# A change to a kernel

A Trainium2 kernel in raw Bass. Each change is traced through the code before it is run; then its result is given, and at the end why.

## The inputs

From the reference program:

~~~python
D_MODEL = 1024
BATCH = 1
SEQ = 256
DEPTH = 1
N_HEADS_ATTN = 8
HEAD_DIM = 64
ATTN_WIDTH = N_HEADS_ATTN * HEAD_DIM
MOBA_BLOCK = 256
MOBA_TOPK = 3
Q_CHUNK = 32
ROPE_THETA = 500000.0
ROT_DIM = HEAD_DIM // 4
CONV_WIDTH = 512
CONV_K = 3
N_BRANCH = 2
IN_COLS = 3 * ATTN_WIDTH + 3 * CONV_WIDTH + N_BRANCH * D_MODEL
N_GROUPS = 4
EXPERTS_PER_GROUP = 8
N_EXPERTS = N_GROUPS * EXPERTS_PER_GROUP
TOPK_IN_GROUP = 2
D_EXPERT = 512
MOE_BLOCK = 128
N_MOD = 6
EPS = 1e-6
PLE_DIM = 256
HG_HEADS = 4
HG_DK = 128
HG_DV = 128
HG_KW = HG_HEADS * HG_DK
HG_VW = HG_HEADS * HG_DV
HG_CHUNK = 64
FOX_HEADS = 8
FOX_DH = 64
FOX_W = FOX_HEADS * FOX_DH
FOX_BLOCK = 128
D_FF = ((-(-8 * D_MODEL // 3) + 255) // 256) * 256
OFF_HG_Q = 0
OFF_HG_F = OFF_HG_Q + HG_KW
OFF_HG_I = OFF_HG_F + HG_KW
OFF_HG_G = OFF_HG_I + HG_VW
OFF_FOX_Q = OFF_HG_G + HG_VW
OFF_FOX_K = OFF_FOX_Q + FOX_W
OFF_FOX_V = OFF_FOX_K + FOX_W
OFF_FOX_F = OFF_FOX_V + FOX_W
OFF_GATE = OFF_FOX_F + FOX_HEADS
def setup_inputs(seed=0):
    out = dict(first_inputs(seed))
    for name, value in second_inputs(seed + 1).items():
        if name != "x":
            out[name + "_2"] = value
    return out
def setup_inputs(seed=0):
    import zlib
    import numpy as np
    out = dict(_drawn_inputs(seed))
    spreads = {}
    factors = {'g_norm1': 4.88,
     'g_norm2': 12.185,
     'g_q': 38.724,
     'g_k': 33.949,
     'conv_b': 37.905,
     'b_rg': 200.0,
     'b_re': 64.0,
     'norm_mix_g_2': 5.412,
     'hg_lb_logits_2': 8.0,
     'hg_onorm_g_2': 31.927,
     'fox_q_norm_g_2': 168.137,
     'fox_k_norm_g_2': 184.277,
     'norm_ffn_g_2': 23.02,
     'norm_ple_g_2': 200.0,
     'p_2': 10.075,
     'w_ple_gate_2': 21.269,
     'w_ple_proj_2': 10.056,
     'fox_f_bias_2': 7.11}
    for name, (base, spread) in spreads.items():
        noise = np.random.default_rng([zlib.crc32(name.encode()), seed]).standard_normal(out[name].shape)
        drawn = base * np.exp(spread * noise) if base else spread * noise
        out[name] = __import__('jax').numpy.asarray(drawn.astype(out[name].dtype))
    for name, factor in factors.items():
        out[name] = (out[name] * factor).astype(out[name].dtype)
    return out
~~~

## The kernel

This version passes the check below. Parts that the changes do not touch are left out, as marked.

~~~python
from contextlib import ExitStack
import concourse.bass as bass
from concourse import mybir
import numpy as np
F32 = mybir.dt.float32
I32 = mybir.dt.int32
F32R = mybir.dt.float32r
ALU = mybir.AluOpType
ACT = mybir.ActivationFunctionType
AX = mybir.AxisListType
P = 128
D = 1024
KD = D // P
T = 256
TT = T // P
HEADS = 8
# ... lines 17 to 20 left out
CT = CW // P
GROUPS = 4
PER_GROUP = 8
EXPERTS = GROUPS * PER_GROUP
ROUTES = GROUPS + EXPERTS
PAIRS = EXPERTS // 2
FE = 512
FT = FE // P
CAP = 64
EXTRA_ROUNDS = T // CAP - 1
DFF = 2816
FFT = DFF // P
HG = 4
# ... lines 34 to 36 left out
COL = 512
SLOTS = 6
SLOT = KD * COL
LEVELS = [64, 32, 16, 8, 4, 2, 1]
SC = 3 * P
C_IDENT = 0
# ... lines 43 to 50 left out
C_IOTA = C_LEVEL + len(LEVELS) * P
# ... lines 52 to 80 left out
    def __init__(self, psum, first, count, order, done, free, released, uncounted=()):
        self.psum, self.first, self.count, self.done, self.free = psum, first, count, done, free
# ... lines 83 to 109 left out
def two_blocks(nc, A, consts, out):
    with ExitStack() as ctx:
        layout = []
        first_view = ExitStack()
        def sb(name, shape, dt=F32):
            layout.append((name, shape, dt))
            return first_view.enter_context(nc.sbuf_tensor(name, shape, dt))
        sems = {}
        def sem(name):
            if name not in sems:
                sems[name] = ctx.enter_context(nc.semaphore(name))
            return sems[name]
        ps = ctx.enter_context(nc.psum_tensor("ps", [P, 8, 512], F32))
# ... lines 123 to 126 left out
        x = sb("x", [P, TT, D])
        hl = sb("hl", [P, KD, T])
        hr = sb("hr", [P, KD, T])
        ya = sb("ya", [P, 2, CT, T])
        arena = sb("arena", [P, 24 * T])
# ... lines 132 to 139 stand in the diff
        wfox = sb("wfox", [P, KD, HEADS])
        br = sb("br", [P, ROUTES])
        gain = sb("gain", [P, 4, DH])
        fbias = sb("fbias", [P, HEADS])
# ... lines 144 to 146 left out
        rs = sb("rs", [P, 10, TT])
# ... lines 148 to 161 left out
        lg = sb("lg", [P, TT, ROUTES])
        r1 = sb("r1", [P, 12, TT])
        flagf = sb("flagf", [1, 2])
        flag = sb("flag", [1, 1], I32)
# ... lines 166 to 171 stand in the diff
        ident = cst[:, C_IDENT:C_IDENT + P]
        ones = cst[:, C_ONES:C_ONES + P]
        causal = cst[:, C_CAUSAL:C_CAUSAL + SC]
        before = cst[:, C_BEFORE:C_BEFORE + P]
        upto = cst[:, C_UPTO:C_UPTO + P]
        iota = cst[:, C_IOTA:C_IOTA + CAP]
# ... lines 178 to 183 left out
        def part(at, tiles):
            return arena[:, at * T:(at + tiles) * T]
        def flat(t, pattern):
            return t.rearrange(pattern)
        qrow = part(0, 4).rearrange("p (t c) -> p t c", t=TT)
        krow = part(4, 4).rearrange("p (t c) -> p t c", t=TT)
        vrow = part(8, 4).rearrange("p (t c) -> p t c", t=TT)
        qT = part(12, 4).rearrange("p (c t) -> p c t", t=T)
# ... lines 192 to 201 stand in the diff
        xnT = gates_flat[:, 0:KD * T].rearrange("p (k t) -> p k t", t=T)
        x1T = hl
        ya_l, ya_r = twin["ya"][:, 0, :, :], twin["ya"][:, 1, :, :]
        yb_l = twin["uy"][:, 0:CT * T].rearrange("p (c t) -> p c t", t=T)
# ... lines 206 to 212 stand in the diff
        sil = part(8, 2)
        hid = part(10, 2)
        hidT = part(12, 2).rearrange("p (f c) -> p f c", f=FT)
        hl_flat, hl_flat_r = (flat(z[:, :, :], "p k t -> p (k t)") for z in (hl, twin["hl"]))
# ... lines 217 to 229 stand in the diff
        qhT = ring[:, SCRATCH, 0:4 * T].rearrange("p (h t) -> p h t", h=HG)
        irow = ring[:, SCRATCH, 4 * T:8 * T].rearrange("p (t c) -> p t c", t=TT)
        yrow = ring[:, SCRATCH, 8 * T:12 * T].rearrange("p (t c) -> p t c", t=TT)
        rsb = ring[:, SCRATCH, 14 * T:15 * T]
# ... lines 234 to 258 left out
        TH = [(t, h) for t in range(TT) for h in range(2)]
# ... lines 260 to 394 left out
        GA, GB, HA, HB = (ps[:, 4 + b, :] for b in range(4))
        chunks, slot_of, arrive_at = {}, {}, {}
        landed, busy = [0] * SLOTS, [None] * SLOTS
# ... lines 398 to 402 left out
        def wide(slot):
            return ring[:, slot, :].rearrange("p (k n) -> p k n", k=KD)
# ... lines 405 to 430 left out
        def weights(name, slot, loads, unit, size=SLOT):
# ... lines 432 to 437 left out
        ROT_NAMES = ("q", "k", "v", "xb", "cg", "bg", "gate0", "gate1", "gate2", "gate3")
        def columns_in(name):
            slot = ROT1[ROT_NAMES.index(name) % 3]
# ... lines 441 to 462 left out
        weights("wo0", 1, [(wide(1), cols(A["w_o"][0], 0))], "wo01")
        weights("wo1", 2, [(wide(2), cols(A["w_o"][0], COL))], "wo11")
        loads1 = list(chunks)
        MOE_SLOT = (4, 3, 0, 5, 1, 2)
# ... lines 467 to 478 stand in the diff
        def slot2():
            return ROT2[(len(split_chunks) - 14) % 3]
        for name in ("fq", "hf", "hq", "fk", "fv", "hi", "hg"):
            weights(name, slot2(), [(wide(slot2()), cols(w_in2, IN2[name]))], name + "1")
# ... lines 483 to 496 left out
        slot = ROT2[(len(split_chunks) - 15) % 3]
        chunk("pproj", slot, [(tall(slot)[:, 0:2, :], rows_of(A["w_ple_proj_2"][0]))], small_after("pp11"))
        DOWN = []
        for n in range(0, FFT, 4):
# ... lines 501 to 503 left out
            last_unit.append(None)
            split_size.append(m * D)
            slot = ROT2[(len(split_chunks) - 15) % 3]
            chunk(f"down{n // 4}", slot, [(tall(slot)[:, 0:m, :], rows_of(wd, n * P, m * P))],
                  (sem("down_chunks"), n // 4 + 1) if n + m < FFT else after("down11"))
# ... lines 509 to 515 stand in the diff
        spare_in = [sem(f"spare_in{s}") for s in range(SLOTS)]
        M = {name: m for m, name in enumerate(split_chunks)}
        def arrived(engine, name):
            engine.wait_ge(chunk_in[slot_of[name]], arrive_at[name])
# ... lines 520 to 536 left out
        def lead_holds(m):
            if m in IN_ARENA:
                return small_after(IN_ARENA[m])
            first = {0: (sem("ada_pairs"), 1), 1: (sem("ada_pairs"), 2), 14: (sem("moe_w3_used"), PAIRS),
                     15: (sem("moe_ys1_done"), PAIRS), M["ple1"]: (sem("down_chunks"), 4)}
# ... lines 542 to 550 left out
        def halves(m):
            size, slot = split_size[m], slot_of[split_chunks[m]]
# ... lines 553 to 569 left out
        expert_w = [A[name][0] for name in ("w1", "w1", "w3", "w3", "w2", "w2")]
        def expert_load(sp_, n, pair, signal):
            w = expert_w[n][bass.ds(2 * pair + n % 2, 1)]
            view = ring[:, MOE_SLOT[n], :]
# ... lines 574 to 581 stand in the diff
        @block.sync
        def _(sp_):
            def load(name):
                if holds[name] is not None:
                    sp_.wait_ge(*holds[name])
                for view, src in chunks[name]:
                    sp_.dma_start(view, src).then_inc(chunk_in[slot_of[name]], 16)
            sp_.dma_start(cst[:, 0:C_FIRST], consts[:, 0:C_FIRST]).then_inc(sem("first_in"), 16)
            for name in loads1:
                load(name)
                if name == "wo0":
                    sp_.wait_ge(*moe_holds[0])
                    expert_load(sp_, 0, 0, chunk_in)
                if name == "g1_1":
                    sp_.dma_start(x[:, :, :], A["x"][0].rearrange("(t p) d -> p t d", p=P)).then_inc(sem("x_in"), 16)
                if name == "g1_3":
                    for n, row in enumerate(("g_q", "g_k", "fox_q_norm_g_2", "fox_k_norm_g_2")):
                        sp_.dma_start(gain[:, n, :], A[row].to_broadcast([P, DH])).then_inc(sem("gain_in"), 16)
                if name == "k":
                    sp_.dma_start(cst[:, C_FIRST:], consts[:, C_FIRST:]).then_inc(sem("cst_in"), 16)
            for n in (1, 2):
# ... lines 603 to 620 stand in the diff
            with sp_.If(more > 0):
                for name in ("w1_used", "w3_used", "ys1_done"):
                    sp_.wait_ge(sem("moe_" + name), PAIRS)
                for n in range(6):
                    expert_load(sp_, n, 0, spare_in)
                with sp_.Fori(1, PAIRS * EXTRA_ROUNDS) as i:
                    e = sp_.snap(i % PAIRS)
                    for n, name in enumerate(MOE_USED):
                        sp_.wait_ge(sem("moe_" + name), i + PAIRS)
                        expert_load(sp_, n, e, spare_in)
                sp_.wait_ge(sem("moe_ys1_done"), PAIRS + PAIRS * EXTRA_ROUNDS)
            for name in loads2:
                load(name)
            for n, (c, t) in enumerate(PLE):
                sp_.wait_ge(sem("out_ready"), n + 1)
                sp_.dma_start(out[0, t * P:(t + 1) * P, c * COL:(c + 1) * COL],
                              x[:, t, c * COL:(c + 1) * COL]).then_inc(sem("out_sent"), 16)
            sp_.wait_ge(sem("out_sent"), 64)
        @block.gpsimd
        def _(pool):
            nc.gpsimd.memset(uT[:, :, 0:2], 0.0).then_inc(sem("pad_ready"), 1)
            def small_loads():
                pool.dma_start(br[:, 0:GROUPS], A["b_rg"].to_broadcast([P, GROUPS])).then_inc(sem("route_in"), 16)
                pool.dma_start(br[:, GROUPS:], A["b_re"].to_broadcast([P, EXPERTS])).then_inc(sem("route_in"), 16)
# ... lines 645 to 654 left out
            def rest_weights(m):
                if len(halves(m)) == 2 and m not in ON_DVE:
                    w, rest, lead = halves(m)[1]
                    pool.wait_ge(sem("w_lead"), lead_done[m + 1])
                    for a in (0, HALF_SLOT // 2):
                        b = a + HALF_SLOT // 2
                        nc.gpsimd.tensor_tensor(rest[:, a:b], w[:, a:b], lead[:, a:b].bitcast(F32),
                                                ALU.subtract).then_inc(sem("w_rest_b"), 1)
            for m in range(M["fq"]):
# ... lines 664 to 670 stand in the diff
                if m == M["pb_b"]:
                    dense.ready(pool, "gate_b31")
                    small.ready(pool, "yt1")
                    pool.dma_start(prows, A["p_2"][0, 0].rearrange("(t p) n -> p t n", p=P)).then_inc(sem("p_in"), 16)
# ... lines 675 to 677 left out
        def _(pe):
            mm = nc.tensor.matmul
# ... lines 680 to 762 left out
            def scores(tag, h):
# ... lines 764 to 767 left out
                if SECOND[tag]:
                    pe.wait_ge(sem("fox_c_ready"), 1)
                    first, second = (fz[:, 0, t * HEADS + h:t * HEADS + h + 1].to_broadcast([P, P]) for t in range(TT))
                    for n, (t, s) in enumerate(((0, 0), (1, 0), (1, 1))):
                        into = o[:, n * P:(n + 1) * P]
# ... lines 773 to 823 left out
            nc.tensor.transpose(o[:, 0:KD], prow[0:KD, :], ident[0:KD, 0:KD]).then_inc(small.done, 1)
# ... lines 825 to 830 left out
            nc.tensor.transpose(o[:, 0:PARAM_N], prow[0:PARAM_N, :], ident[0:PARAM_N, 0:PARAM_N]).then_inc(small.done, 1)
# ... lines 832 to 891 left out
            def logits(t):
                o = small.claim(pe, f"lgt{t}")
                pe.wait_ge(sem("wrs_ready"), KD)
                for k in range(KD):
                    pe.wait_ge(sem("x1T_ready"), 2 * t + k // 4 + 1)
                    last = mm(o[:, 0:ROUTES], lhsT=x1T[:, k, t * P:(t + 1) * P], rhs=wrs[:, k, :], start=k == 0,
                              stop=k == KD - 1)
                last.then_inc(small.done, 1)
            route_transposes(TH[2:3])
# ... lines 901 to 908 stand in the diff
            chosen = rt[:, 0, :, :]
            mm(o[:, 0:32], lhsT=before, rhs=chosen[:, 0, :], start=True, stop=True)
            mm(o[:, 32:64], lhsT=before, rhs=chosen[:, 1, :], start=True, stop=False)
# ... lines 912 to 940 stand in the diff
                for t in range(TT):
                    last = mm(GB[:, T:T + 2], lhsT=S[:, t, :], rhs=wgt[:, t, bass.ds(2 * i + col0, 2)], start=t == 0,
                              stop=t == TT - 1)
                last.then_inc(sem("moe_st_done"), 1)
            def w2_rows(e, f, half, early):
                at = f * D + half * COL
# ... lines 947 to 969 stand in the diff
                        for e in range(2):
                            last = mm(Y[slots_of(e), :], lhsT=hidT[:, f, slots_of(e)],
                                      rhs=w2_rows(e, f, half, early),
                                      start=f == 0, stop=f == FT - 1)
                    last.then_inc(sem(f"moe_ys{half}_done"), 1)
            def combine(i, done):
                pe.wait_ge(sem("moe_st_ready"), 3 * i + 3 * done + 3)
                for half in range(2):
                    pe.wait_ge(sem("moe_ys_ready"), 2 * i + 2 * done + half + 1)
                    cols_ = slice(half * COL, (half + 1) * COL)
                    for t in range(TT):
                        into, stationary = dense.bank(f"moe{2 * t + half}"), ST[:, t * P:(t + 1) * P]
                        mm(into, lhsT=stationary, rhs=ys_l[:, cols_], start=False, stop=False, skip_group_check=True)
                        mm(into, lhsT=stationary, rhs=ys_r[:, cols_], start=False, stop=True,
# ... lines 984 to 1013 stand in the diff
                return sem("norm_rest"), KD * t + k + 1
            def fox_gate_logits():
                o = small.claim(pe, "foxr")
# ... lines 1017 to 1064 left out
            def hgrn_values():
                pe.wait_ge(*small.released["diagb"])
                pe.wait_ge(*rows_ready("hi", 1))
                for t in range(TT):
                    o = small.claim(pe, f"ho{t}")
                    for h in range(HG):
                        into, v = o[:, h * P:(h + 1) * P], irow[:, :, h * P:(h + 1) * P]
# ... lines 1072 to 1080 left out
            for name in UNITS2:
# ... lines 1082 to 1084 left out
                else:
                    at = ATT2_AT.get((name, "mid"))
                    middle = None if at is None else lambda: attention_step("_b", att2[at])
# ... lines 1088 to 1130 left out
            for m in range(FFN_CHUNKS):
                for t in range(TT):
                    middle = None if (m, t) != (0, 0) else lambda: norm_transposes("xf", x3_ready, TH[2:4])
# ... lines 1134 to 1156 left out
            def down_tile(f, t):
                c = f // 4
                m, first = M[f"down{c}"], DOWN[c][0]
# ... lines 1160 to 1182 left out
            for n, (c, t) in enumerate(PLE):
                middle = None if n else lambda: norm_transposes("xp", x4_ready, TH[2:4])
                token_rows(f"ple{c}{t}", f"ple{c}", t, lambda t, k: (sem("norm_rest"), 2 * TT * KD + KD * t + k + 1), middle)
        @block.scalar
        def _(act_):
# ... lines 1188 to 1240 left out
            def merged_leads(tag, t):
                for h in range(2):
                    src = small.ready(act_, f"mt{tag}{t}{h}")
                    af(lead_h[:, 4 * h:4 * h + 4, t * P:(t + 1) * P], src.rearrange("p (k t) -> p k t", t=P),
                       ACT.Copy).then_inc(sem("merged_lead"), 1)
            param_load("c")
            src = small.ready(act_, "cT")
            af(sc_c[:, 0, :], src[:, 0:KD], ACT.Copy).then_inc(sem("c_ready"), 1)
# ... lines 1249 to 1255 left out
            af(pcol[:, :], src[:, 0:PARAM_N], ACT.Copy).then_inc(sem("pcol_ready"), 1)
            act_.wait_ge(sem("lb_sub_ready"), 1)
            af(lbt[:, 2:4, :], lbt[:, 0:2, :], ACT.Exp).then_inc(sem("lb_exp_ready"), 1)
            for t, h in TH:
                src = small.ready(act_, f"xt{t}{h}")
                af(xnT[:, 4 * h:4 * h + 4, t * P:(t + 1) * P], src.rearrange("p (k t) -> p k t", t=P),
                   ACT.Copy).then_inc(sem("xnT_ready"), 1)
            lead_weights(0)
            def modulation_sums(group):
# ... lines 1265 to 1270 left out
                af(ada_acc(group), src, ACT.Copy).then_inc(sem("acc_copied"), 1)
            def modulation_columns(group):
                src = small.ready(act_, f"cols_{group}")
                c = ADA_GROUPS[group][0]
                af(mod[:, 4 * c:4 * c + 16].rearrange("p (c j) -> p c j", c=4),
                   src[:, 0:16].rearrange("p (j c) -> p c j", c=4), ACT.Copy).then_inc(sem("mod_raw"), 1)
            def modulation_row(c):
                src = small.ready(act_, f"ada{c}")
                into = (ga1b if c < 6 else ga2b)[:, (c % 2) * COL:(c % 2 + 1) * COL]
                af(into, src, ACT.Identity, scale=0.5 if c < 6 else 1.0).then_inc(sem("ga_ready"), 1)
# ... lines 1281 to 1287 left out
            for unit in UNITS1:
# ... lines 1289 to 1309 left out
                if unit == "gate00":
                    for n in range(2):
                        act_.wait_ge(sem("yb_ready"), n + 1)
                        af(two_tiles(yb_l, n), two_tiles(ybT, n), ACT.Copy).then_inc(sem("yb_lead"), 1)
# ... lines 1314 to 1319 left out
            def x1_ready(t, h):
                return sem("x1_ready"), 2 * t + h + 1
            def x1_columns(t, h):
                src = small.ready(act_, f"x1t{t}{h}")
# ... lines 1324 to 1330 stand in the diff
            square(0, 1, 1, x1_ready)
            x1_columns(0, 0)
            x1_columns(0, 1)
            square(1, 0, 1, x1_ready)
            x1_columns(1, 0)
# ... lines 1336 to 1347 stand in the diff
                    for k in range(4):
                        af(xs[:, k, :], GA[:, k * P:(k + 1) * P], ACT.Identity, scale=scale2[:, k:k + 1],
                           bias=mod[:, 3 * KD + k:3 * KD + k + 1]).then_inc(sem("moe_xs0_ready"), 1)
# ... lines 1351 to 1360 stand in the diff
                        af(ys_l[:, cols_], ys[:, cols_], ACT.Copy).then_inc(sem("moe_ys_lead"), 1)
                n = PAIRS * rounds
                tokens_out(done + 1)
                with act_.Fori(0, n - 1) as i:
                    one_pair(i, True)
                one_pair(n - 1, False)
            act_.wait_ge(sem("fox_in"), 32)
            af(wf_lead, wfox[:, :, :], ACT.Copy).then_inc(sem("wfox_lead"), 1)
# ... lines 1369 to 1371 left out
            with act_.If(more > 0):
                experts(EXTRA_ROUNDS, PAIRS)
                act_.wait_ge(sem("moe_combined"), 4 * PAIRS * (1 + EXTRA_ROUNDS))
            for t in range(TT):
                act_.wait_ge(sem("moe_combined"), 4 * PAIRS - 3 + t)
                af(x[:, t, 0:COL], dense.bank(f"moe{2 * t}"), ACT.Copy).then_inc(sem("x2_left"), 1)
# ... lines 1378 to 1382 left out
            def decay(n):
                act_.wait_ge(sem("diff_ready"), n + 1)
                af(E[n % 2], E[n % 2], ACT.Exp).then_inc(sem("decay_ready"), 1)
            for unit in UNITS2:
# ... lines 1387 to 1391 left out
                if unit == "fq0":
                    src = small.ready(act_, "foxr")
                    af(fox_rows[0:HEADS, :], src[0:HEADS, 0:T], ACT.Copy).then_inc(sem("fox_rows"), 1)
# ... lines 1395 to 1400 left out
                elif name == "hf":
                    if u == 0:
                        act_.wait_ge(sem("fox_abs_ready"), 1)
                        af(fz[:, 2, :], fz[:, 1, :], ACT.Exp, scale=-1.0).then_inc(sem("fox_exp_ln"), 1)
                    act_.wait_ge(sem("hf_scaled"), u + 1)
                    af(two_tiles(khT, u), two_tiles(khT, u), ACT.Exp, scale=-1.0).then_inc(sem("hf_exp"), 1)
                    if u == 1:
# ... lines 1408 to 1412 left out
                        af(QE[0], khT, ACT.Exp, scale=-1.0).then_inc(sem("sigmoid_ready"), 1)
# ... lines 1414 to 1419 left out
                elif name == "hg":
                    src = dense.ready(act_, unit)
                    af(sg[:, u, :], src, ACT.Tanh, scale=rs[:, 3, u:u + 1]).then_inc(sem("hg_tanh"), 1)
                else:
                    n = int(name[-1])
                    src = dense.ready(act_, unit)
                    af(gates[:, u, n * COL:(n + 1) * COL], src, ACT.Tanh, scale=rs[:, 3, u:u + 1]).then_inc(sem("gates_ready"), 1)
                if unit == "fq1":
                    src = small.ready(act_, "rsb")
                    af(rsb, src[:, 0:T], ACT.Copy).then_inc(sem("rsb_ready"), 1)
# ... lines 1430 to 1507 left out
        def _(dve):
# ... lines 1509 to 1586 left out
            def pair(src):
# ... lines 1588 to 1598 left out
            def gated_b(tag, t, h):
# ... lines 1600 to 1603 left out
                into = merged[:, t, h * COL:(h + 1) * COL]
# ... lines 1605 to 1685 left out
            for n in range(HEADS + 4):
# ... lines 1687 to 1706 left out
                if n in (6, 7):
                    u = n - 6
                    dve.wait_ge(sem("yb_lead"), u + 1)
                    v.tensor_tensor(two_tiles(yb_r, u), two_tiles(ybT, u), two_tiles(yb_l, u).bitcast(F32),
                                    ALU.subtract).then_inc(sem("yb_rest"), 1)
# ... lines 1712 to 1737 left out
            for n, (c, t) in enumerate(WO):
# ... lines 1739 to 1743 left out
                into = x[:, t, c * COL:(c + 1) * COL]
                v.tensor_tensor(into, into, wo_tmp, ALU.add).then_inc(sem("x1_ready"), 1)
# ... lines 1746 to 1769 left out
            v.tensor_tensor(rt[:, 7, :, 0:GROUPS], g, wide_(r1[:, 0, :], GROUPS), ALU.subtract).then_inc(sem("route_sub_ready"), 1)
# ... lines 1771 to 1774 left out
                return a.unsqueeze(3).to_broadcast([P, TT, GROUPS, PER_GROUP])
            link(v.tensor_tensor(by_group(rt[:, 3, :, :]), by_group(e), per_group(gsel), ALU.mult))
            link(v.tensor_tensor(by_group(rt[:, 4, :, :]), by_group(rt[:, 3, :, :]), per_group(rt[:, 2, :, 0:GROUPS]), ALU.add))
            first_max(rt[:, 4, :, :], EXPERTS, r1[:, 2, :], rt[:, 1, :, :], rt[:, 3, :, :], r1[:, 1, :])
# ... lines 1779 to 1785 stand in the diff
                                        rt[:, 0, :, :], ALU.add, ALU.mult))
            def slots_of_round(r):
                link(v.tensor_scalar(rank[:, :, r * EXPERTS:(r + 1) * EXPERTS], rt[:, 5, :, :], -1.0 - CAP * r, None, ALU.add))
            def one_hot(col):
# ... lines 1790 to 1804 stand in the diff
            link(v.tensor_tensor(r1[:, 11, :], r1[:, 10, :], r1[:, 6, :], ALU.mult))
            link(v.tensor_tensor(rt[:, 3, :, :], rt[:, 1, :, :], wide_(r1[:, 10, :], EXPERTS), ALU.mult))
            link(v.tensor_tensor(rt[:, 4, :, :], rt[:, 2, :, :], wide_(r1[:, 11, :], EXPERTS), ALU.mult))
            for r in range(1 + EXTRA_ROUNDS):
# ... lines 1809 to 1812 left out
            def experts(first_round, rounds, done):
                col0 = first_round * EXPERTS
                def tokens_out(count):
                    dve.wait_ge(sem("moe_gather1_done"), count)
                    for j in range(4):
                        k = 4 + j
                        v.tensor_scalar(xs[:, k, :], GB[:, j * P:(j + 1) * P], scale2[:, k:k + 1],
                                        mod[:, 3 * KD + k:3 * KD + k + 1], ALU.mult, ALU.add).then_inc(sem("moe_xs1_ready"), 1)
                def one_pair(i, more_pairs):
                    dve.wait_ge(sem("moe_st_done"), i + done + 1)
                    for e_ in range(2):
                        v.tensor_copy(place_w[e_ * CAP:(e_ + 1) * CAP, :],
                                      GB[e_ * CAP:(e_ + 1) * CAP, T + e_:T + e_ + 1]).then_inc(sem("moe_st_ready"), 1)
                    v.tensor_copy(ST, GB[:, 0:T]).then_inc(sem("moe_st_ready"), 1)
                    if more_pairs:
                        one_hot(2 * i + col0 + 2)
                    dve.wait_ge(sem("moe_sil_ready"), i + done + 1)
                    dve.wait_ge(sem("moe_w3_used"), i + done + 1)
                    v.tensor_tensor(hid, sil, HB, ALU.mult).then_inc(sem("moe_hid_ready"), 1)
                    if more_pairs:
                        tokens_out(i + done + 2)
                    dve.wait_ge(sem("moe_st_ready"), 3 * i + 3 * done + 3)
                    for half, Y in enumerate((HA, HB)):
                        cols_ = slice(half * COL, (half + 1) * COL)
                        dve.wait_ge(sem(f"moe_ys{half}_done"), i + done + 1)
                        v.scalar_tensor_tensor(ys[:, cols_], Y, place_w, ga2b[:, cols_], ALU.mult,
                                               ALU.mult).then_inc(sem("moe_ys_scaled"), 1)
                        dve.wait_ge(sem("moe_ys_lead"), 2 * i + 2 * done + half + 1)
                        v.tensor_tensor(ys_r[:, cols_], ys[:, cols_], ys_l[:, cols_].bitcast(F32),
                                        ALU.subtract).then_inc(sem("moe_ys_ready"), 1)
                if first_round > 0:
                    one_hot(col0)
                n = PAIRS * rounds
                tokens_out(done + 1)
                with dve.Fori(0, n - 1) as i:
                    one_pair(i, True)
                one_pair(n - 1, False)
            dve.wait_ge(sem("wfox_lead"), 1)
            v.tensor_tensor(wf_rest, wfox[:, :, :], wf_lead.bitcast(F32), ALU.subtract).then_inc(sem("wfox_rest"), 1)
# ... lines 1852 to 1854 left out
            with dve.If(more > 0):
                experts(1, EXTRA_ROUNDS, PAIRS)
                dve.wait_ge(sem("moe_combined"), 4 * PAIRS * (1 + EXTRA_ROUNDS))
            for t in range(TT):
                dve.wait_ge(sem("moe_combined"), 4 * PAIRS - 1 + t)
# ... lines 1860 to 1864 left out
            v.tensor_copy(rs[:, 8, :], rs[:, 2, :]).then_inc(sem("rs_ready"), 1)
            v.tensor_scalar(rs[:, 3, :], rs[:, 2, :], 0.5, None, ALU.mult).then_inc(sem("rs_ready"), 1)
# ... lines 1867 to 1942 left out
            def scores_out(n):
# ... lines 1944 to 1953 left out
                else:
# ... lines 1955 to 1957 left out
                    for t in range(TT):
                        into = scT[:, t * HG:(t + 1) * HG, :].rearrange("p n (b two m) -> p n b two m", two=2, m=m)[:, :, :, 1, :]
# ... lines 1960 to 2033 left out
            for n, (c, t) in enumerate(WO):
                src = dense.ready(dve, f"wo_b{c}{t}")
                into = x[:, t, c * COL:(c + 1) * COL]
# ... lines 2037 to 2067 left out
            for n, (t, h) in enumerate(TH):
                src = dense.ready(dve, f"down{t}{h}")
                into = x[:, t, h * COL:(h + 1) * COL]
# ... lines 2071 to 2076 left out
            for n, (c, t) in enumerate(PLE):
                dve.wait_ge(sem("ple_tanh"), n + 1)
                into = x[:, t, c * COL:(c + 1) * COL]
# ... lines 2080 to 2100 left out
~~~

## The check

Each version is built for the chip and then run in the instruction-level simulator with its race detector on. The run must end, and the outputs must be finite and agree with the reference within bounds. A version can fail by a data race, a semaphore race, a deadlock, NaN or inf, wrong values, a read of memory that it has not written, or a refusal by the build. The simulator fills memory that was never written with NaN and refuses most reads of bytes that still belong to an earlier tile. The race detector takes semaphore waits and drains, with what follows from them, as order. Queue order serves between TensorE's matmuls and transposes, except in the row-tile case below; on another engine it does not order a compute instruction's write after an earlier compute instruction's read, whatever the distance. It also counts as data races, when nothing orders them, two engines on one PSUM bank and 32-partition quadrant, reads included; two matmuls from different row tiles of one tiling mode into one bank and quadrant; and two Pool instructions in which different Q7 cores both read or both write the same 16 partitions, the cores being counted from each operand's start partition. A wait on an engine's compute instruction covers its earlier compute instructions. Most reads of SBUF or PSUM bytes last written under another tensor's name are refused, padding included.

## Change 1, to the kernel above

~~~diff
--- before.py
+++ after.py
@@ -132,8 +132,7 @@
         uy = sb("uy", [P, CT * (T + 2) + CT * T])
         ga2b = sb("ga2b", [P, D])
         gates = sb("gates", [P, TT, 2 * D])
-        sp = sb("sp", [P, 4, SC])
-        pT = sb("pT", [P, 2, SC])
+        spp = sb("spp", [P, 6 * SC])
         acc = sb("acc", [P, 2, COL])
         cpad = sb("cpad", [P, KD, 32])
         wr = sb("wr", [P, KD, ROUTES])
@@ -166,6 +165,8 @@
         first_view.close()
         twin = {name: ctx.enter_context(nc.sbuf_tensor(name + "_r", shape, F32R if dt == F32 else dt))
                 for name, shape, dt in layout}
+        sp = spp[:, 0:4 * SC].rearrange("p (a b) -> p a b", b=SC)
+        pT = spp[:, 4 * SC:].rearrange("p (a b) -> p a b", b=SC)
         UY = CT * (T + 2)
         uT, uT_flat = uy[:, 0:UY].rearrange("p (c t) -> p c t", t=T + 2), uy[:, 0:UY]
         ybT, ybT_flat = uy[:, UY:].rearrange("p (c t) -> p c t", t=T), uy[:, UY:]
@@ -192,10 +193,10 @@
         kT = part(16, 4).rearrange("p (c t) -> p c t", t=T)
         xbT = part(20, 4).rearrange("p (c t) -> p c t", t=T)
         ga1b = part(0, 4)
-        sp_flat = flat(sp[:, :, :], "p a b -> p (a b)")
+        sp_flat = spp[:, 0:4 * SC]
         norm_tmp = sp_flat[:, 0:2 * CW]
         rtmp = sp_flat[:, 2 * CW:].rearrange("p (n r) -> p n r", n=4)
-        pT_flat = flat(pT[:, :, :], "p a b -> p (a b)")
+        pT_flat = spp[:, 4 * SC:]
         gates_flat = flat(gates[:, :, :], "p t c -> p (t c)")
         merged = gates[:, :, 0:D]
         xn = flat(ya[:, :, :, :], "p a c t -> p (a c t)").rearrange("p (t d) -> p t d", t=TT)
@@ -206,7 +207,8 @@
         yb_r = twin["uy"][:, UY:].rearrange("p (c t) -> p c t", t=T)
         lead_h, rest_h = twin["hl"], twin["hr"]
         wf_lead, wf_rest = (twin["wfs"][:, n, :, :] for n in range(2))
-        S = part(0, 1).rearrange("p (t c) -> p t c", t=TT)
+        S_r = twin["arena"][:, 0:T].rearrange("p (t c) -> p t c", t=TT)
+        S = S_r.bitcast(F32)
         place_w = part(1, 1)[:, 0:1]
         ST = twin["arena"][:, 2 * T:3 * T]
         xs = part(4, 4).rearrange("p (k c) -> p k c", k=KD)
@@ -217,13 +219,14 @@
         ys = hl_flat[:, 0:D]
         ys_r, ys_l = hl_flat_r[:, 0:D], hl_flat_r[:, D:2 * D]
         early_w2 = [gates_flat[:, 0:2 * D], gates_flat[:, 2 * D:4 * D], part(14, 8), uy[:, 0:2 * D]]
+        early_w1 = [flat(x[:, :, :], "p t d -> p (t d)"), spp[:, 0:2 * D]]
         wrs = sp_flat[:, 0:KD * ROUTES].rearrange("p (k n) -> p k n", k=KD)
         brx = sp_flat[:, KD * ROUTES:(KD + 1) * ROUTES]
         RANKS = (1 + EXTRA_ROUNDS) * EXPERTS + 2
         hr_flat = flat(hr[:, :, :], "p k t -> p (k t)")
         rank = hr_flat[:, 0:TT * RANKS].rearrange("p (t n) -> p t n", t=TT)
         wgt = hr_flat[:, TT * RANKS:2 * TT * RANKS].rearrange("p (t n) -> p t n", t=TT)
-        rt = hr_flat[:, 2 * TT * RANKS:2 * TT * RANKS + 8 * TT * EXPERTS].rearrange("p (n t e) -> p n t e", t=TT, e=EXPERTS)
+        rt = part(22, 2).rearrange("p (n t e) -> p n t e", t=TT, e=EXPERTS)
         SCRATCH = 2
         khT = xbT
         bT = uT_flat[:, 0:HG * T].rearrange("p (h t) -> p h t", h=HG)
@@ -467,12 +470,15 @@
         MOE_USED = ("w1_used", "w1_used", "w3_used", "w3_used", "ys1_done", "ys1_done")
         busy[3], busy[5] = after("pb11"), after("wo11")
         moe_holds = [busy[slot] for slot in MOE_SLOT]
+        BESIDE = {0: (1,), 4: (0, 2), 5: (0, 2)}
         moe_in_base = []
         for n, (slot, name) in enumerate(zip(MOE_SLOT, MOE_USED)):
-            first = n // 4
-            moe_in_base.append(landed[slot] + 16 * (1 - first))
-            landed[slot] += 16 * (PAIRS - first)
+            moe_in_base.append(landed[slot] + 16)
+            landed[slot] += 16 * (PAIRS - len(BESIDE.get(n, ())))
             busy[slot] = sem("moe_" + name), PAIRS
+        def in_ring(n, i):
+            beside = BESIDE.get(n, ())
+            return moe_in_base[n] + 16 * (i - (sum(b < i for b in beside) if isinstance(i, int) else len(beside)))
         IN2 = dict(hq=0, hf=512, hi=1024, hg=1536, fq=2048, fk=2560, fv=3072)
         GATE2 = 3584 + HEADS
         ROT2 = (4, 3, 0)
@@ -509,7 +515,9 @@
         for n in range(2):
             weights(f"ple{n}", slot2(), [(wide(slot2()), cols(A["w_ple_gate_2"][0], n * COL))], f"ple{n}1")
         loads2 = [name for name in chunks if name not in loads1]
-        xp = flat(ya[:, :, :, :], "p a c t -> p (a c t)").rearrange("p (t k q) -> p t k q", t=TT, q=P)
+        xp_l = flat(twin["ya"][:, :, :, :], "p a c t -> p (a c t)").rearrange("p (t k q) -> p t k q", t=TT, q=P)
+        xp_r = [z.rearrange("p (k q) -> p k q", q=P) for z in
+                (flat(twin["acc"][:, :, :], "p a c -> p (a c)"), flat(twin["hr"][:, :, :], "p k t -> p (k t)")[:, D:2 * D])]
         def fourth(row, h, j):
             return row[:, h * COL:(h + 1) * COL].rearrange("p (q j) -> p j q", j=4)[:, j, :]
         chunk_in = [sem(f"chunk_in{s}") for s in range(SLOTS)]
@@ -574,8 +582,12 @@
             src = w.rearrange("e (h p j) n -> p (e h) (j n)", p=P, j=2 if n >= 4 else 4)
             view = view.rearrange("p (h r) -> p h r", h=2)
             sp_.dma_start(view, src).then_inc(signal[MOE_SLOT[n]], 16)
-        def early_w2_load(sp_, e):
-            src = expert_w[4][e].rearrange("(h p j) n -> h p (j n)", p=P, j=2)
+        def early_w1_load(sp_):
+            src = expert_w[0][2].rearrange("(h p j) n -> h p (j n)", p=P, j=4)
+            for h in range(2):
+                sp_.dma_start(early_w1[h], src[h]).then_inc(sem("early_w1_in"), 16)
+        def early_w2_load(sp_, pair, e):
+            src = expert_w[4][2 * pair + e].rearrange("(h p j) n -> h p (j n)", p=P, j=2)
             for h in range(2):
                 sp_.dma_start(early_w2[2 * e + h], src[h]).then_inc(sem("early_w2_in"), 16)
         block = ctx.enter_context(nc.Block())
@@ -603,18 +615,29 @@
                 sp_.wait_ge(*moe_holds[n])
                 expert_load(sp_, n, 0, chunk_in)
             sp_.wait_ge(*small_after("mt11"))
-            early_w2_load(sp_, 0)
+            early_w2_load(sp_, 0, 0)
             sp_.wait_ge(*after("wo01"))
-            early_w2_load(sp_, 1)
+            early_w2_load(sp_, 0, 1)
             for n, pair in ((3, 0), (4, 1), (5, 1)):
                 sp_.wait_ge(*moe_holds[n])
                 expert_load(sp_, n, pair, chunk_in)
-            for n in range(4):
-                sp_.wait_ge(sem("moe_" + MOE_USED[n]), 1)
-                expert_load(sp_, n, 1, chunk_in)
+            sp_.wait_ge(sem("moe_gather1_done"), 1)
+            early_w1_load(sp_)
+            sp_.wait_ge(sem("moe_w1_used"), 1)
+            expert_load(sp_, 1, 1, chunk_in)
+            expert_load(sp_, 0, 2, chunk_in)
+            sp_.wait_ge(sem("moe_w3_used"), 1)
+            expert_load(sp_, 2, 1, chunk_in)
+            expert_load(sp_, 3, 1, chunk_in)
+            sp_.wait_ge(sem("moe_ys1_done"), 1)
+            for e in range(2):
+                early_w2_load(sp_, 2, e)
+            for n in (1, 2, 3):
+                sp_.wait_ge(sem("moe_" + MOE_USED[n]), 2)
+                expert_load(sp_, n, 2, chunk_in)
             sp_.wait_ge(sem("flag_ready"), 1)
             more = sp_.value_load(flag[0:1, 0:1], min_val=0, max_val=1)
-            with sp_.Fori(2, PAIRS) as i:
+            with sp_.Fori(3, PAIRS) as i:
                 for n, name in enumerate(MOE_USED):
                     sp_.wait_ge(sem("moe_" + name), i)
                     expert_load(sp_, n, i, chunk_in)
@@ -664,7 +687,7 @@
                 rest_weights(m)
                 if m == M["v"]:
                     small_loads()
-            pool.wait_ge(sem("moe_ys1_done"), 1)
+            pool.wait_ge(sem("moe_ys1_done"), 3)
             nc.gpsimd.memset(scT, 0.0).then_inc(sem("scores_zeroed"), 1)
             for m in range(M["fq"], M["pproj"]):
                 rest_weights(m)
@@ -901,8 +924,11 @@
             logits(0)
             route_transposes(TH[3:4])
             logits(1)
-            for n, (t, h) in enumerate(TH):
+            def keep_x(n):
+                t, h = TH[n]
                 mm(dense.claim(pe, f"moe{n}"), lhsT=ident, rhs=x[:, t, h * COL:(h + 1) * COL], start=True, stop=True)
+            for n in range(3):
+                keep_x(n)
             o = small.claim(pe, "rank")
             pe.wait_ge(sem("cst_in"), 16)
             pe.wait_ge(sem("chosen_ready"), 1)
@@ -912,29 +938,39 @@
             mm(o[:, 32:64], lhsT=ones, rhs=chosen[:, 0, :], start=False, stop=True)
             mm(o[:, 64:96], lhsT=ones, rhs=chosen[:, 0, :], start=True, stop=False)
             mm(o[:, 64:96], lhsT=ones, rhs=chosen[:, 1, :], start=False, stop=True).then_inc(small.done, 1)
+            keep_x(3)
             for name in small_order[n_block1 - 4:n_block1]:
                 pe.wait_ge(*small.released[name])
-            def gather():
-                for n, G in enumerate((GA, GB)):
-                    for j in range(4):
-                        for t in range(TT):
-                            last = mm(G[:, j * P:(j + 1) * P], lhsT=xp[:, t, 4 * n + j, :], rhs=S[:, t, :],
-                                      start=t == 0, stop=t == TT - 1)
-                    last.then_inc(sem(f"moe_gather{n}_done"), 1)
+            def gather(n):
+                for j in range(4):
+                    into, k = (GA, GB)[n][:, j * P:(j + 1) * P], 4 * n + j
+                    for t in range(TT):
+                        mm(into, lhsT=xp_l[:, t, k, :], rhs=S_r[:, t, :], start=t == 0, stop=False)
+                        last = mm(into, lhsT=xp_r[t][:, k, :], rhs=S_r[:, t, :], start=False, stop=t == TT - 1)
+                last.then_inc(sem(f"moe_gather{n}_done"), 1)
             def slots_of(e):
                 return slice(e * CAP, (e + 1) * CAP)
-            def up(n, H, i, signal, base):
-                for e in range(2):
-                    pe.wait_ge(signal[MOE_SLOT[2 * n + e]], base[2 * n + e] + 16 * i)
+            def chunk_ready(n, i, done):
+                if done:
+                    pe.wait_ge(spare_in[MOE_SLOT[n]], 16 + 16 * i)
+                else:
+                    pe.wait_ge(chunk_in[MOE_SLOT[n]], in_ring(n, i))
+            def up(n, H, i, done, beside=False):
+                if beside:
+                    pe.wait_ge(sem("early_w1_in"), 32)
+                else:
+                    chunk_ready(2 * n, i, done)
+                chunk_ready(2 * n + 1, i, done)
                 for k in range(KD):
+                    if n == 0 and k % 4 == 0:
+                        pe.wait_ge(sem(f"moe_xs{k // 4}_ready"), 4 * i + 4 * done + 4)
                     for e in range(2):
-                        last = mm(H[slots_of(e), :], lhsT=xs[:, k, slots_of(e)], rhs=wide(MOE_SLOT[2 * n + e])[:, k, :],
-                                  start=k == 0, stop=k == KD - 1)
+                        if beside and e == 0:
+                            w = early_w1[k // 4][:, (k % 4) * COL:(k % 4 + 1) * COL]
+                        else:
+                            w = wide(MOE_SLOT[2 * n + e])[:, k, :]
+                        last = mm(H[slots_of(e), :], lhsT=xs[:, k, slots_of(e)], rhs=w, start=k == 0, stop=k == KD - 1)
                 last.then_inc(sem(("moe_w1_used", "moe_w3_used")[n]), 1)
-            def first_up(i, done, signal, base):
-                for n in range(2):
-                    pe.wait_ge(sem(f"moe_xs{n}_ready"), 4 * i + 4 * done + 4)
-                up(0, HA, i, signal, base)
             def places(i, done, col0):
                 for t in range(TT):
                     nc.tensor.transpose(GB[:, t * P:(t + 1) * P], S[:, t, :], ident)
@@ -947,23 +983,25 @@
                 if early:
                     return early_w2[2 * e + f // 2][:, at % (2 * D):at % (2 * D) + COL]
                 return ring[:, MOE_SLOT[4 + e], at:at + COL]
-            def middle(i, done, signal, base, col0, more_pairs, early=False):
+            def middle(i, done, col0, more_pairs, early=0):
                 places(i, done, col0)
-                up(1, HB, i, signal, base)
+                up(1, HB, i, done)
                 if more_pairs:
                     pe.wait_ge(sem("moe_s_ready"), 4 * i + 4 * done + 8)
-                    pe.wait_ge(sem("moe_st_ready"), 3 * i + 3 * done + 3)
-                    gather()
-                    pe.wait_ge(sem("moe_xs0_ready"), 4 * i + 4 * done + 8)
+                    gather(0)
+                pe.wait_ge(sem("moe_sil_ready"), i + done + 1)
                 pe.wait_ge(sem("moe_hid_ready"), i + done + 1)
                 for f in range(FT):
-                    last = nc.tensor.transpose(GA[:, f * P:(f + 1) * P], hid[:, (f // 2) * T + f % 2:(f // 2 + 1) * T:2], ident)
+                    last = nc.tensor.transpose(HA[:, f * P:(f + 1) * P], hid[:, (f // 2) * T + f % 2:(f // 2 + 1) * T:2], ident)
                 last.then_inc(sem("moe_hidT_done"), 1)
+                if more_pairs:
+                    pe.wait_ge(sem("moe_st_ready"), 3 * i + 3 * done + 3)
+                    gather(1)
                 if early:
-                    pe.wait_ge(sem("early_w2_in"), 64)
+                    pe.wait_ge(sem("early_w2_in"), 64 * early)
                 else:
                     for e in range(2):
-                        pe.wait_ge(signal[MOE_SLOT[4 + e]], base[4 + e] + 16 * i)
+                        chunk_ready(4 + e, i, done)
                 pe.wait_ge(sem("moe_hidT_ready"), i + done + 1)
                 for half, Y in enumerate((HA, HB)):
                     for f in range(FT):
@@ -984,30 +1022,34 @@
                            skip_group_check=True).then_inc(sem("moe_combined"), 1)
             def first_gather(done):
                 pe.wait_ge(sem("moe_s_ready"), 4 * done + 4)
-                pe.wait_ge(sem("xp_ready"), 4)
-                gather()
-            def experts(rounds, done, signal, base, col0, early):
-                n = PAIRS * rounds
-                first_up(0, done, signal, base)
-                def turn(i, early=False):
-                    middle(i, done, signal, base, col0, True, early)
-                    pe.wait_ge(sem("moe_ys_scaled"), 2 * i + 2 * done + 1)
-                    first_up(i + 1, done, signal, base)
-                    combine(i, done)
-                if early:
-                    turn(0, True)
-                with pe.Fori(int(early), n - 1) as i:
-                    turn(i)
-                middle(n - 1, done, signal, base, col0, False)
-                combine(n - 1, done)
+                for n in range(2):
+                    pe.wait_ge(sem("xp_rest"), 2 * n + 2)
+                    gather(n)
+            def turn(i, done, col0, early=0):
+                middle(i, done, col0, True, early)
+                pe.wait_ge(sem("moe_ys_scaled"), 2 * i + 2 * done + 1)
+                up(0, HA, i + 1, done, early == 1)
+                combine(i, done)
+            def last_turn(i, done, col0):
+                middle(i, done, col0, False)
+                combine(i, done)
             first_gather(0)
             pe.wait_ge(sem("flag_ready"), 1)
             more = pe.value_load(flag[0:1, 0:1], min_val=0, max_val=1)
-            experts(1, 0, chunk_in, moe_in_base, 0, True)
+            up(0, HA, 0, 0)
+            turn(0, 0, 0, 1)
+            turn(1, 0, 0)
+            turn(2, 0, 0, 2)
+            with pe.Fori(3, PAIRS - 1) as i:
+                turn(i, 0, 0)
+            last_turn(PAIRS - 1, 0, 0)
             with pe.If(more > 0):
                 pe.wait_ge(sem("moe_ys_scaled"), 2 * PAIRS)
                 first_gather(PAIRS)
-                experts(EXTRA_ROUNDS, PAIRS, spare_in, [16] * 6, EXPERTS, False)
+                up(0, HA, 0, PAIRS)
+                with pe.Fori(0, PAIRS * EXTRA_ROUNDS - 1) as i:
+                    turn(i, PAIRS, EXPERTS)
+                last_turn(PAIRS * EXTRA_ROUNDS - 1, PAIRS, EXPERTS)
             def x2_ready(t, h):
                 return sem(("x2_left", "x2_right")[h]), t + 1
             def hm_ready(t, k):
@@ -1324,7 +1366,7 @@
                 af(x1T[:, 4 * h:4 * h + 4, t * P:(t + 1) * P], src.rearrange("p (k t) -> p k t", t=P),
                    ACT.Copy).then_inc(sem("x1T_ready"), 1)
             def x1_permuted(t, h):
-                af(xp[:, t, 4 * h:4 * h + 4, :], x[:, t, h * COL:(h + 1) * COL].rearrange("p (q j) -> p j q", j=4),
+                af(xp_l[:, t, 4 * h:4 * h + 4, :], x[:, t, h * COL:(h + 1) * COL].rearrange("p (q j) -> p j q", j=4),
                    ACT.Identity, scale=rs[:, 1, t:t + 1]).then_inc(sem("xp_ready"), 1)
             dense.ready(act_, "pa11")
             square(0, 0, 1, x1_ready)
@@ -1336,12 +1378,13 @@
             square(1, 1, 1, x1_ready)
             x1_columns(1, 1)
             act_.wait_ge(sem("rs1_ready"), 1)
-            for t, h in TH:
-                x1_permuted(t, h)
+            for h in range(2):
+                for t in range(TT):
+                    x1_permuted(t, h)
             act_.wait_ge(sem("route_sub_ready"), 1)
             af(rt[:, 6, :, 0:GROUPS], rt[:, 7, :, 0:GROUPS], ACT.Exp).then_inc(sem("route_exp_ready"), 1)
-            act_.wait_ge(sem("second_ready"), 1)
-            af(r1[:, 6, :], r1[:, 5, :], ACT.Exp).then_inc(sem("second_exp_ready"), 1)
+            act_.wait_ge(sem("route_sub_ready"), 2)
+            af(r1[:, 6, :], r1[:, 5, :], ACT.Exp).then_inc(sem("route_exp_ready"), 1)
             def experts(rounds, done):
                 def tokens_out(count):
                     act_.wait_ge(sem("moe_gather0_done"), count)
@@ -1351,10 +1394,10 @@
                 def one_pair(i, more_pairs):
                     act_.wait_ge(sem("moe_w1_used"), i + done + 1)
                     af(sil, HA, ACT.Silu).then_inc(sem("moe_sil_ready"), 1)
+                    act_.wait_ge(sem("moe_hidT_done"), i + done + 1)
+                    af(hidT, HA.rearrange("p (f c) -> p f c", c=P), ACT.Copy).then_inc(sem("moe_hidT_ready"), 1)
                     if more_pairs:
                         tokens_out(i + done + 2)
-                    act_.wait_ge(sem("moe_hidT_done"), i + done + 1)
-                    af(hidT, GA.rearrange("p (f c) -> p f c", c=P), ACT.Copy).then_inc(sem("moe_hidT_ready"), 1)
                     for half in range(2):
                         act_.wait_ge(sem("moe_ys_scaled"), 2 * i + 2 * done + half + 1)
                         cols_ = slice(half * COL, (half + 1) * COL)
@@ -1779,7 +1822,15 @@
             link(v.scalar_tensor_tensor(rt[:, 5, :, :], rt[:, 1, :, :], -2.0 * BIG, rt[:, 4, :, :], ALU.mult, ALU.add))
             first_max(rt[:, 5, :, :], EXPERTS, r1[:, 3, :], rt[:, 2, :, :], rt[:, 3, :, :], r1[:, 1, :])
             v.tensor_tensor(rt[:, 0, :, :], rt[:, 1, :, :], rt[:, 2, :, :], ALU.add).then_inc(sem("chosen_ready"), 1)
-            v.tensor_tensor(r1[:, 5, :], r1[:, 3, :], r1[:, 2, :], ALU.subtract).then_inc(sem("second_ready"), 1)
+            v.tensor_tensor(r1[:, 5, :], r1[:, 3, :], r1[:, 2, :], ALU.subtract).then_inc(sem("route_sub_ready"), 1)
+            def x1_rests(h):
+                for t in range(TT):
+                    dve.wait_ge(sem("xp_ready"), 2 * h + t + 1)
+                    v.scalar_tensor_tensor(xp_r[t][:, 4 * h:4 * h + 4, :],
+                                           x[:, t, h * COL:(h + 1) * COL].rearrange("p (q j) -> p j q", j=4), rs[:, 1, t:t + 1],
+                                           xp_l[:, t, 4 * h:4 * h + 4, :].bitcast(F32), ALU.mult,
+                                           ALU.subtract).then_inc(sem("xp_rest"), 1)
+            x1_rests(0)
             src = small.ready(dve, "rank")
             dve.wait_ge(sem("chosen_ready"), 1)
             link(v.scalar_tensor_tensor(rt[:, 5, :, :], src[:, 0:TT * EXPERTS].rearrange("p (t n) -> p t n", t=TT), 1.0,
@@ -1790,15 +1841,16 @@
                 for e_ in range(2):
                     for t in range(TT):
                         place = rank[:, t, bass.ds(col + e_, 1)]
-                        v.tensor_scalar(S[:, t, e_ * CAP:(e_ + 1) * CAP], iota, place, None,
+                        v.tensor_scalar(S_r[:, t, e_ * CAP:(e_ + 1) * CAP], iota, place, None,
                                         ALU.is_equal).then_inc(sem("moe_s_ready"), 1)
             slots_of_round(0)
             one_hot(0)
             release(v.tensor_reduce(flagf[:, 0:1], src[0:1, 64:96], AX.X, ALU.max), small, "rank")
             v.tensor_scalar(flag[:, :], flagf[:, 0:1], float(CAP), None, ALU.is_gt).then_inc(sem("flag_ready"), 1)
+            x1_rests(1)
             dve.wait_ge(sem("route_exp_ready"), 1)
             link(v.tensor_reduce(r1[:, 7, :], rt[:, 6, :, 0:GROUPS], AX.X, ALU.add))
-            dve.wait_ge(sem("second_exp_ready"), 1)
+            dve.wait_ge(sem("route_exp_ready"), 2)
             link(v.tensor_scalar(r1[:, 8, :], r1[:, 6, :], 1.0, None, ALU.add))
             link(v.tensor_tensor(r1[:, 9, :], r1[:, 7, :], r1[:, 8, :], ALU.mult))
             link(v.reciprocal(r1[:, 10, :], r1[:, 9, :]))
~~~

### Trace

1. Hunks in order.
- `sp` and `pT` become views of one tensor `spp` [P, 2304]; `sp_flat` and `pT_flat` follow.
- `S_r` is arena columns 0:256 under the F32R twin; `S` is its F32 bitcast.
- `early_w1` is x plus `spp[:, 0:2048]`; `rt` moves from `hr` to `part(22, 2)`.
- `BESIDE` and `in_ring` replace the base arithmetic.
- `xp` becomes `xp_l` (ya twin) and `xp_r` (acc twin, `hr` twin columns 1024:2048).
- sync: new `early_w1_load`, `early_w2_load` with a pair, new load order, `Fori(3, PAIRS)`.
- gpsimd: the memset waits for `moe_ys1_done` 3.
- TensorE: `keep_x` split, `gather(n)` in split precision, `chunk_ready`, `up` with `beside`, hid transposes into HA, `turn`/`last_turn`.
- ScalarE: `xp_l` order h then t, hidT from HA before `tokens_out`, second exp on `route_sub_ready` 2.
- VectorE: `x1_rests`, one-hot into `S_r`, renamed waits.

2. Sizes. `spp` is 6·384 = 2304 columns, the same total as 1536 + 768. `rt` needs 8·2·32 = 512 = 2T columns, so it ends at 24T, the arena's end. `early_w2[2]` is `part(14, 8)`, ending at 22T, so it does not touch `rt`. RANKS = 130, so rank and wgt end at column 520 of `hr`; `xp_r[1]` starts at 1024. Each `xp_r` view is 8·128 = 1024 columns. No overlap.

3. Does `rt` overwrite a live `xbT` or a weight kept in the arena? VectorE writes `rt` after the block-one `x1_ready` adds. Those adds consume the wo tiles, so the conv and projection reads of block one have fed them already. `chosen = rt[:, 0]` is written under `arena` and read under it. Closed for the printed users.

4. `xp` rests. ScalarE increments `xp_ready` in order (h0,t0), (h0,t1), (h1,t0), (h1,t1). VectorE waits `2 * h + t + 1`: 1, 2, then 3, 4. It reads x, `rs[:, 1]` and `xp_l`; ScalarE waited on `rs1_ready` and `x1_ready` before, so VectorE's own earlier writes are ordered through that semaphore. The Trainium skill, on VectorE, warns that its drain does not make a same-engine read-after-write safe; here the semaphore path does. Output and both inputs are [P, 4, 128]. TensorE waits `xp_rest` 2 for gather 0 (k 0..3, h = 0) and 4 for gather 1. All of `xp_r` is written before its reads.

5. Could writing `xp_r` race with old users of acc or `hr`? The printed modulation copies and the merged rests are consumed before x1 exists. The naming is also sound: rank and wgt are written as `hr` at 0:520, the rest as `hr_r` from 1024. Left-out users of acc cannot be checked.

6. Gather arithmetic: per j, the matmuls are l(t0) start, r(t0), l(t1), r(t1) stop, all F32R, N = 128. The page on PSUM in the Trainium skill says `first_mm` clears bits of the bank but not data; each j group finishes before the next starts, so earlier columns survive. `S` as lhsT in `places` is F32 over `arena_r`, the name under which VectorE wrote it.

7. Routing semaphores. VectorE increments `route_sub_ready` for the group subtract and then for r1[5]; ScalarE waits 1 and 2, and increments `route_exp_ready` twice; VectorE waits 1 and 2. One engine feeds each count, in order. Before `route_sub_ready` 1, ScalarE needs only `rs1_ready` and the x1 transposes, so `x1_rests(0)` forms no cycle.

8. `early_w1` into x and `spp`. Sync waits `moe_gather1_done` 1. TensorE order puts all four `keep_x`, `logits` (reading `wrs`) and attention before it; `xp_rest` 4 puts VectorE's x and `brx` reads before it; `xp_ready` puts ScalarE's squares and permutes before it. Does VectorE's work after `x1_rests(1)` still use `spp`? The printed lines use r1 and `rt`, which is in the arena. Lines 1809 to 1812 are not shown and are not guessed at. x is written again only after `moe_combined` 61 or more, long after the reads.

9. Contents: `expert_w[0][2]` is w1 of expert 2, which is pair 1, e = 0. Source rows are (h p j), j = 4; slot index k in the ring is h = k//4, j = k%4; `early_w1[k // 4][:, (k % 4) * COL:...]` agrees. Two DMAs give 32, the waited value.

10. Chunk counts. n = 0 loads pairs 0, 2, 3, ..: `in_ring(0,0)` = base, (0,2) = base + 16, (0,3) = base + 32. Pair 1 uses `beside`. n = 4 loads 1, 3, ..: (4,1) = base, (4,3) = base + 16·(3−2), (4,15) = base + 208, the 14th load. `landed` grows 16·15 and 16·14, matching. A register index subtracts the whole count and is at least 3, which is right.

11. Sync order. After `moe_w1_used` 1: n=1 pair 1 and n=0 pair 2; pair 1 reads only slot n=1 and the side copy, so slot n=0 is free. After `moe_w3_used` 1: pair 1 of w3. After `moe_ys1_done` 1: early w2 pair 2, whose buffers pair 0 has finished with. Then pair 2 for n = 1, 2, 3 at count 2. `Fori` trip 3: n=0 waits `moe_w1_used` 3, n=4 waits `moe_ys1_done` 3; pair 2 needs nothing still behind these. Trip 15 waits 15. `early_w2_in` reaches 64, then 128 only after the first wait was passed. Each slot semaphore has one load in flight. The scT memset at `moe_ys1_done` 3 follows pair 2's reads of the early buffers.

12. TensorE turn, pair 0. `up(0)` waits xs0/xs1 4, which also orders wgt, since VectorE's `tokens_out` comes after it. `places` fills GB, `up(1)` fills HB. `gather(0)` waits `moe_s_ready` 8 and writes GA, whose readers closed at xs0 4. Transposes wait `moe_sil_ready` 1 (HA read done) and `moe_hid_ready` 1. `gather(1)` waits `moe_st_ready` 3, which ends VectorE's reads of GB. Y writes HA after `moe_hidT_ready` 1; HB was freed by hid. Is there a PSUM clash by bank and quadrant? Each reuse has its wait, as the Trainium skill's rule on PSUM asks.

13. Cycle check: ScalarE does silu, waits hidT, copies, then waits gather0 2, already issued ahead of the transposes. VectorE does st copies, one-hot, hid, then waits gather1 2. TensorE needs only hid before `gather(1)`. ScalarE rewrites xs 0..3 after gather0, which follows `up(1)`'s reads. The middle trip i = 7 has waits 36 for one-hot and 24 for st, matching four and three increments per pair. The last pair skips gathers on every engine.

14. Spare rounds: counts start at `16 + 16 * i` on `spare_in`; ring loads match. `xp_l`, `xp_r` and S stay intact; `moe_s_ready` 68 comes from `one_hot(col0)`. GA and GB are free by then.

15. `keep_x(3)` after rank: VectorE's release of rank does not wait for it, and moe3's bank is freed by x1 work already required. Closed.

16. The riskiest new access is the DMA of w1 over x and `spp`; `sp_.wait_ge(sem("moe_gather1_done"), 1)`, with `xp_rest` behind it, closes it for every printed reader. No fault stands. What remains open is only unseen users of acc, of arena columns 22T on, and of `spp`. The forecast is that the version passes.

Verdict before the run: it passes the check (chance of passing: 84 in 100).

### Result

The version passed the check. It also gave the right result on a Trainium2 chip.

## Why change 1 passed

A near version read memory that it had not written, or went out of bounds:

~~~text
RuntimeError: Attempt to read data for sbuf tensor arena (id: 14) accessed memory that's potentially conflicting with
  - arena_r (line 166, 
~~~

From that version to this one (the hunks that bear on the fault; 7 others are left out):

~~~diff
--- before.py
+++ after.py
@@ -208,6 +208,6 @@
         lead_h, rest_h = twin["hl"], twin["hr"]
         wf_lead, wf_rest = (twin["wfs"][:, n, :, :] for n in range(2))
-        S = part(0, 1).rearrange("p (t c) -> p t c", t=TT)
         S_r = twin["arena"][:, 0:T].rearrange("p (t c) -> p t c", t=TT)
+        S = S_r.bitcast(F32)
         place_w = part(1, 1)[:, 0:1]
         ST = twin["arena"][:, 2 * T:3 * T]
~~~

The riskiest spot is the one-hot table `S`. VectorE now writes it as `v.tensor_scalar(S_r[:, t, ...])`, a view of `twin["arena"]`, so the bytes carry the name `arena_r`. `places` still reads it in F32: `nc.tensor.transpose(GB[:, t * P:(t + 1) * P], S[:, t, :], ident)`, as does the weight matmul `lhsT=S[:, t, :]`. The line `S = S_r.bitcast(F32)` keeps these reads under the name that wrote the bytes.

The near version had `S = part(0, 1).rearrange(...)`, a view of `arena`, over the same columns 0:256. Its message says that a read for `arena` met memory conflicting with `arena_r`. The failing read is likely one of those in `places`; the message does not name the instruction. The deciding rule is the check's: most reads of SBUF or PSUM bytes last written under another tensor's name are refused. The address is the same either way, so harm on a chip from this naming is unlikely (not run for the near version).

The other new risk, w1 loaded over `x` and `spp`, is held by `sp_.wait_ge(sem("moe_gather1_done"), 1)`, behind `xp_rest` 4. Seven other hunks between the near version and this one are not printed; the near version's message does not concern this load.

The trace in hindsight. The forecast was right. Step 6 decided it: "`S` as lhsT in `places` is F32 over `arena_r`, the name under which VectorE wrote it". Step 7 is false in "ScalarE needs only `rs1_ready` and the x1 transposes": ScalarE also passes `dense.ready(act_, "pa11")` and the `x1_ready` waits of `square`. Both belong to work ahead of the routing, so no cycle follows. Step 13 is too narrow in "TensorE needs only hid before `gather(1)`": `middle` also waits for `moe_s_ready`, `moe_sil_ready`, `moe_st_ready` and the w3 chunks, but VectorE's and ScalarE's parts come before `hid` in their own order, so again no cycle follows. Step 14 is false in saying that S stays intact: `one_hot` rewrites `S_r` for every pair, and `one_hot(col0)` fills it anew for the spare rounds, which is what the wait for 68 covers. The recounted numbers hold: RANKS 130, end 520, base + 208 as the 14th load, 36 and 24 at i = 7, 68 for the spare rounds. Steps 3, 5 and 8 rested partly on left-out users of the arena, `acc` and `spp`; the pass settles those for the simulator's run, and the chip gave the right result.

To carry over. When a change writes a buffer through its F32R twin, check that every remaining F32 reader takes a bitcast of that twin view and not a view of the original tensor at the same columns, unless the bytes are written again under the original name before the read.
